# A change to a kernel

A Trainium2 kernel in raw Bass. Each change is traced through the code before it is run; then its result is given, and at the end why.

## The inputs

From the reference program:

~~~python
D_MODEL = 1024
BATCH = 1
SEQ = 256
DEPTH = 2
D_FF = 2816
FFN_HALF = 0.5
DN_HEAD_DIM = 128
DN_HEADS = D_MODEL // 128
DN_WIDTH = DN_HEADS * DN_HEAD_DIM
DN_CONV = 4
DN_CHUNK = 64
SB_HEAD_DIM = 128
SB_HEADS = D_MODEL // 128
SB_WIDTH = SB_HEADS * SB_HEAD_DIM
SB_BLOCK = 128
IN_SIZES = (3 * DN_WIDTH, DN_WIDTH, DN_HEADS, DN_HEADS, SB_WIDTH, SB_WIDTH, SB_WIDTH, D_MODEL, D_MODEL)
N_IN = 4 * DN_WIDTH + 2 * DN_HEADS + 3 * SB_WIDTH + 2 * D_MODEL
RMS_EPS = 1e-6
L2_EPS = 1e-6
HEAD_DIM = 64
MLA_HEADS = 6
MLA_NOPE = 64
MLA_ROPE = 32
MLA_V = 64
MLA_Q_RANK = 256
MLA_KV_RANK = 128
ROPE_THETA = 10000.0
MLA_Q_BLOCK = 128
MOBA_HEADS = 6
MOBA_BLOCK = 256
MOBA_TOPK = 3
MOBA_Q_CHUNK = 32
DIL_PATTERNS = ((128, 1), (512, 4), (2048, 16))
DIL_GROUP_HEADS = 4
DIL_HEADS = DIL_GROUP_HEADS * len(DIL_PATTERNS)
N_ALIBI = DIL_HEADS + MOBA_HEADS
N_BRANCHES = 3
NORM_EPS = 1e-6
NEG_INF = -1e30
MLA_IN = MLA_Q_RANK + MLA_KV_RANK + MLA_ROPE
MLA_OUT = MLA_HEADS * MLA_V
def setup_inputs(seed=0):
    out = dict(first_inputs(seed))
    for name, value in second_inputs(seed + 1).items():
        if name != "x":
            out[name + "_2"] = value
    return out
def setup_inputs(seed=0):
    import zlib
    import numpy as np
    out = dict(_drawn_inputs(seed))
    spreads = {}
    factors = {'ffn1_norm_2': 8.0,
     'mix_norm_2': 8.0,
     'q_norm_2': 8.0,
     'kv_norm_2': 8.0,
     'ffn2_norm_2': 8.0,
     'final_norm_2': 5.171}
    for name, (base, spread) in spreads.items():
        noise = np.random.default_rng([zlib.crc32(name.encode()), seed]).standard_normal(out[name].shape)
        drawn = base * np.exp(spread * noise) if base else spread * noise
        out[name] = jnp.asarray(drawn.astype(out[name].dtype))
    for name, factor in factors.items():
        out[name] = (out[name] * factor).astype(out[name].dtype)
    return out
~~~

## The kernel

This version passes the check below. Parts that the changes do not touch are left out, as marked.

~~~python
from contextlib import ExitStack
import numpy as np
import concourse.bass as bass
from concourse import mybir
F32 = mybir.dt.float32
F32R = mybir.dt.float32r
ACT = mybir.ActivationFunctionType
ALU = mybir.AluOpType
AX = mybir.AxisListType
ds = bass.ds
P = 128
D = 1024
KC = D // P
T = 256
NT = T // P
F = 2816
LAYERS = 2
# ... lines 18 to 24 stand in the diff
def const_table():
    j = np.arange(P)[:, None]
    i = np.arange(P)[None, :]
    parts = {
        "ident": (i == j),
# ... lines 30 to 50 left out
    at, where = 0, {}
# ... lines 52 to 74 left out
OUT1 = [("a", 256 * i) for i in range(1, 4)] + [("out", 0), ("out", 2)] + [("out_half", i) for i in range(4, 8)]
MIX2 = ([("mvr", 0), ("mvr", 1)] + [("mob", 416 + 256 * i) for i in range(3)] + [("cq", 0), ("ckv", 256)]
        + [("dilx" if i in (1, 4) else "dil", 1568 + 256 * i) for i in range(6)] + [("dv", 3104), ("uq", 0), ("kv", 0), ("dv", 3360), ("dv", 3616)]
        + [("gate", 3872 + 256 * i) for i in range(12)])
OUT2 = [("br", 256 * i) for i in range(4)] + [("out", 0), ("out", 2), ("out", 4)] + [("out_half", 6), ("out_half", 7)]
# ... lines 80 to 108 stand in the diff
        loads0 = [a + LAYERS * b for a, b in zip(loads0, loads)]
    return out
def in_layer(block_plan, k, layer):
    phases, n, loads, base0, loads0 = block_plan
    p = phases[k]
    return Phase(layer * n + (base0 + p.base), [layer * loads[s] + (loads0[s] + p.loads[s]) for s in range(RING)],
                 p.items, p.before)
def build(nc, a, consts_dram, out_dram):
    where = const_table()[1]
    ncol = max(b for _, b in where.values())
    with ExitStack() as ctx:
        top = [(nc.sbuf_base + 63) // 64 * 64]
        def put(name, shape, dt=F32, at=None):
            here = top[0] if at is None else at
            t = nc.alloc_sbuf_tensor_at(name, [P] + shape, dt, offset=here)
            size = 4 * int(np.prod(shape))
            if at is None:
                top[0] = (here + size + 63) // 64 * 64
            assert here + size <= nc.sbuf_usable_end, (name, here + size, nc.sbuf_usable_end)
            return t
# ... lines 129 to 137 left out
        rstd = put("rstd", [NT])
# ... lines 139 to 144 left out
        raw = [put(f"raw{s}", [ITEM]) for s in range(RING)]
        w_hi = [put(f"w_hi{s}", [ITEM], F32R) for s in range(RING)]
        w_lo = [put(f"w_lo{s}", [ITEM], F32R) for s in range(RING)]
        xn_at = top[0]
        xn_hi = put("xn_hi", [KC, T], F32R)
# ... lines 150 to 161 stand in the diff
        pair = [b[:, :].rearrange("p (c t) -> p c t", c=2) for b in bank]
        def sem(name):
            return ctx.enter_context(nc.semaphore(name))
        s_const = sem("identity_loaded")
# ... lines 166 to 177 left out
        s_xT = sem("x_transposed")
# ... lines 179 to 181 left out
        loaded = [sem(f"slot{s}_loaded") for s in range(RING)]
        s_hi = sem("item_hi")
        s_lo = sem("item_lo")
# ... lines 185 to 187 left out
        s_used = sem("item_used")
        s_down = sem("way_down")
        s_x = sem("x_updated")
        s_sq = sem("squares")
        s_base = sem("mean_square_part")
        s_root = sem("root_ready")
        s_rstd = sem("rstd_ready")
        s_xhi = sem("normed_hi")
# ... lines 196 to 201 stand in the diff
        s_hlo = sem("hidden_lo")
        s_y = sem("out_ready")
        s_yact = sem("out_ready_act")
        s_stored = sem("stored")
        first = [FFN_LIST, MIX1, OUT1, FFN_LIST]
        second = [FFN_LIST, MIX2, OUT2, FFN_LIST]
        plans = plan(first, second)
# ... lines 209 to 215 left out
        b4 = [b[:, :].rearrange("p (h n) -> p h n", h=4) for b in bank]
        def tok(c):
            return slice(P * c, P * c + P)
# ... lines 219 to 222 left out
        def rows(w):
            return w.rearrange("(k p) n -> p k n", p=P)
        def cols(w, at, n=256):
            return rows(w)[:, :, at:at + n] if isinstance(at, int) else rows(w)[:, :, ds(at, n)]
        def slot_view(t, k, n):
            return t[:, 0:k * n].rearrange("p (k n) -> p k n", k=k)
        def bring(sp, slot, dst, src, free=None):
            sp.lower_val(src.offset * 4)
            if free is not None:
                sp.wait_ge(s_lo, free)
            sp.dma_start(dst, src).then_inc(loaded[slot], 16)
# ... lines 234 to 240 left out
        def split_hi(act, p, j):
            slot, kind = j % RING, p.items[j][0]
            act.wait_ge(loaded[slot], p.loaded(j))
            act.wait_ge(s_used, p.freed(j))
            act.activation(in_order(kind, slot, w_hi), as_loaded(kind, slot), ACT.Copy).then_inc(s_hi, 1)
        def split_lo(dve, p, j):
            slot, kind = j % RING, p.items[j][0]
            dve.wait_ge(s_hi, p.base + (j + 1))
            dve.tensor_tensor(in_order(kind, slot, w_lo), as_loaded(kind, slot),
                              in_order(kind, slot, w_hi).bitcast(F32), ALU.subtract).then_inc(s_lo, 1)
# ... lines 251 to 256 left out
        def product(pe, out, a_hi, a_lo, b_hi, b_lo, start, stop, check=False):
            pe.matmul(out, a_hi, b_hi, start=start, stop=False, skip_group_check=check)
            pe.matmul(out, a_hi, b_lo, start=False, stop=False, skip_group_check=check)
            return pe.matmul(out, a_lo, b_hi, start=False, stop=stop, skip_group_check=check)
        def first_tokens(pe, p, q):
            n = width(p.items[0][0]) // 4
            for t in range(NT):
                for j in range(2):
# ... lines 265 to 267 left out
                    hi, lo = slot_view(w_hi[j], 4, n), slot_view(w_lo[j], 4, n)
# ... lines 269 to 276 left out
                    if t == 1:
                        mm.then_inc(s_used, 1)
        def features(pe, slot, out, in_hi, in_lo, k=KC, n=256, off=0, m=P):
            hi = slot_view(w_hi[slot][:, off:off + k * n], k, n)
            lo = slot_view(w_lo[slot][:, off:off + k * n], k, n)
# ... lines 282 to 286 left out
        def by_tiles(pe, p, j, out, in_hi, in_lo, ready, count):
            slot = j % RING
            pe.wait_ge(s_lo, p.base + (j + 1 + START))
            hi, lo = slot_view(w_hi[slot], KC, 256), slot_view(w_lo[slot], KC, 256)
            for kc in range(KC):
                if kc % 2 == 0:
                    pe.wait_ge(ready, count + (kc // 2 + 1))
# ... lines 294 to 296 left out
            mm.then_inc(s_used, 1)
        def tokens(pe, slot, out, in_hi, in_lo, k=KC, n=256, off=0):
            hi = slot_view(w_hi[slot][:, off:off + k * n], k, n)
            lo = slot_view(w_lo[slot][:, off:off + k * n], k, n)
# ... lines 301 to 305 left out
        def half(n):
            return slice(512 * n, 512 * n + 512)
# ... lines 308 to 311 left out
        def bring_rows(sp, t):
            sp.dma_start(x[:, t, half(0)], a["x"].rearrange("b (t p) d -> p (b t) d", p=P)[:, t, half(0)]
                         ).then_inc(s_xpart[t], 16)
        def bring_right(sp):
            sp.dma_start(x[:, :, half(1)], a["x"].rearrange("b (t p) d -> p (b t) d", p=P)[:, :, half(1)]
                         ).then_inc(s_xpart[2], 16)
        def spread_gain_pe(pe, n):
            pe.wait_ge(s_gain_row, 16)
            pe.matmul(bank[4 + n][:, :], one_row[0:1, :], gain[0:1, half(n)], start=True,
# ... lines 321 to 327 stand in the diff
            if c < 3:
                dve.wait_ge(s_down, 3 * (q - 1) + (c + 1))
            else:
                dve.wait_ge(s_used, done)
            dve.scalar_tensor_tensor(out=x[:, t, half(n)], in0=bank[2 * t + n][:, :], scalar=scale,
                                     in1=x[:, t, half(n)], op0=ALU.mult, op1=ALU.add).then_inc(s_x, 1)
            dve.drain()
        def first_x_dve(dve, q, c, order, done, scale):
            if c < 3:
                dve.wait_ge(s_xpart[c], 16)
            dve.memset(spare[:, START + c:START + c + 1], 0.0).then_inc(s_x, 1)
        def gain_dve(dve, q, c, order):
# ... lines 340 to 345 left out
            dve.tensor_tensor(xg[:, c, :], x[:, t, half(n)], spread, ALU.mult).then_inc(s_xg, 1)
        def low_dve(dve, q, c, order):
            src, hi, lo = turned_x(order, c)
            dve.wait_ge(s_xhi, 4 * q + (c + 1))
            dve.tensor_tensor(lo, src, hi.bitcast(F32), ALU.subtract).then_inc(s_xlo, 1)
        def high_act(act, q, c, order):
            src, hi, _ = turned_x(order, c)
            act.wait_ge(s_xT, 4 * q + (c + 1))
            act.activation(hi, src, ACT.Copy).then_inc(s_xhi, 1)
        def square_act(act, q, t, updates):
            act.wait_ge(s_x, 4 * q + updates)
            act.activation(squared[:, t, :], x[:, t, :], ACT.Square, accum_out=squares[:, t:t + 1])
            act.drain()
        def root_act(act, t):
            act.activation(root[:, t], squares[:, t], ACT.Sqrt, bias=eps_col[:, 0:1],
                           scale=1.0 / D).then_inc(s_root, 1)
        def turn_pe(pe, q, c, order):
# ... lines 363 to 366 left out
            mm.then_inc(s_xT, 1)
# ... lines 368 to 519 left out
        def token_root_act(act, q, t):
            act.wait_ge(s_base, NT * (q // 3) + (t + 1))
            act.activation(root[:, t:t + 1], squares[:, 2 * t + 1:2 * t + 2], ACT.Sqrt, bias=mean_square[:, t:t + 1],
                           scale=1.0 / D).then_inc(s_root, 1)
# ... lines 524 to 541 left out
        def mean_square_dve(dve, q, t):
            dve.wait_ge(s_sq, mixers(q) + (2 * t + 1))
            dve.tensor_scalar(mean_square[:, t:t + 1], squares[:, 2 * t:2 * t + 1], 1.0 / D, EPS, ALU.mult,
                              ALU.add).then_inc(s_base, 1)
        def scaled_gain_dve(dve, q, t):
# ... lines 547 to 550 left out
            dve.drain()
            for n in range(2):
                dve.scalar_tensor_tensor(out=xg[:, 2 * t + n, :], in0=x[:, t, half(n)], scalar=rstd[:, t:t + 1],
                                         in1=gain[:, half(n)], op0=ALU.mult, op1=ALU.mult).then_inc(s_xg, 1)
        def to_mixer_dve(dve, q, p, update, low_of_rows):
# ... lines 556 to 566 left out
            split_lo_half(dve, p, 1, 1, s_lo)
# ... lines 568 to 570 left out
            low_dve(dve, q, 3, BY_ROWS)
            split_lo(dve, p, 2)
            if q == 1:
                vecs_dve(dve)
# ... lines 575 to 587 stand in the diff
                    sp.dma_start(dst[:, k, 0, :], cols(gate_w, gate_at)[:, k, :]).then_inc(signal, 16)
                    sp.dma_start(dst[:, k, 1, :], cols(up_w, up_at)[:, k, :]).then_inc(signal, 16)
                    if signal is s_first:
# ... lines 591 to 799 stand in the diff
        def out_pe(pe, p, j0, ready, count, sizes):
            first = [sum(sizes[:i]) for i in range(len(sizes))]
            last = len(sizes) - 1
            def part(i, kk, t, n):
                slot = (j0 + i) % RING
                hi, lo = slot_view(w_hi[slot], sizes[i], D), slot_view(w_lo[slot], sizes[i], D)
                kc = first[i] + kk
                return product(pe, bank[2 * t + n][:, :], xn_hi[:, kc, tok(t)], xn_lo[:, kc, tok(t)],
                               hi[:, kk, half(n)], lo[:, kk, half(n)], kc == 0, kc == KC - 1, True)
            def item(i):
                pe.wait_ge(s_lo, p.base + (j0 + i + 1 + START))
                pe.wait_ge(ready, count + (first[i] // 2 + 1))
            for i in range(last - 1):
# ... lines 813 to 817 left out
                mm.then_inc(s_used, 1)
            def finish(pe, c, order):
                t, n = order[c]
                for i in (last - 1, last):
# ... lines 822 to 825 left out
                    if c == 3:
                        mm.then_inc(s_used, 1)
# ... lines 828 to 907 left out
        s_blk = sem("blocks_loaded")
# ... lines 909 to 955 left out
        def read_by(j):
            if KINDS1[j] in BY_DVE:
                return s_readv, READ_DVE, sum(k in BY_DVE for k in KINDS1[:j + 1])
            if KINDS1[j] in BY_CONV:
                return s_conv, 12, sum(k in BY_CONV for k in KINDS1[:j + 1])
            return s_read, READ_ACT, sum(k not in BY_DVE + BY_CONV for k in KINDS1[:j + 1])
        def wait_read(engine, l, j):
            signal, per_layer, count = read_by(j)
# ... lines 964 to 970 stand in the diff
                    bring(sp, j % RING, dst, src, free)
                    free = None
        def out_rows(w, slot, kc, n):
            return [(slot_view(slot, n, D), rows(w)[:, kc:kc + n, :])]
        def mixer1_sp(sp, pm, po, l):
# ... lines 976 to 986 left out
            def before(j):
# ... lines 988 to 1074 left out
        def turn_kq_pe(pe, l, n):
            src = (kT, qT)[n // 4]
# ... lines 1077 to 1702 left out
        S = put("scores", [3, 384], at=shared + 79872)
# ... lines 1704 to 2216 left out
        block = ctx.enter_context(nc.Block())
# ... lines 2218 to 2361 left out
~~~

## The check

Each version is built for the chip and then run in the instruction-level simulator with its race detector on. The run must end, and the outputs must be finite and agree with the reference within bounds. A version can fail by a data race, a semaphore race, a deadlock, NaN or inf, wrong values, a read of memory that it has not written, or a refusal by the build. The simulator fills memory that was never written with NaN and refuses most reads of bytes that still belong to an earlier tile.

## Change 1, to the kernel above

~~~diff
--- before.py
+++ after.py
@@ -18,7 +18,7 @@
 UNITS = F // 256
 ITEM = 2048
 RING = 3
-FFN_ITEMS = 3 * UNITS
+HIDDEN_SLOTS = 4
 EPS = 1e-6
 NEG = -1e30
 HEADS = 8
@@ -80,29 +80,66 @@
 def width(kind):
     return {"ba": KC * 16, "mvr": 4 * 416, "ckv": KC * 128, "uq": 2 * 576, "kv": 768, "out_half": D}.get(kind, ITEM)
 def copies(kind):
-    return {"gu": 2, "mvr": 2, "br": 3}.get(kind, 1)
+    return {"g0": 2, "g1": 2, "b11": 2, "b21": 2, "mvr": 2, "br": 3}.get(kind, 1)
 START = RING
+UNIT_PLAN = (("one", 0), ("one", 1), ("two", 2), ("one", 4), ("two", 5), ("one", 7), ("two", 8), ("one", 10))
+ONES = [u for kind, u in UNIT_PLAN if kind == "one"]
+TWOS = [u for kind, u in UNIT_PLAN if kind == "two"]
+def ffn_items():
+    out, behind = [], []
+    for kind, u in UNIT_PLAN:
+        downs = [("dn", w) for w in behind]
+        if kind == "one":
+            out += [("g0", u), ("g1", u)] + downs
+            behind = [u]
+        else:
+            out += [("b11", u)] + downs + [(k, u) for k in ("b21", "t1", "t2", "b22", "t3", "t4")]
+            behind = [u, u + 1]
+    return out + [("dn", w) for w in behind]
+FFN_LIST = ffn_items()
+FFN_ITEMS = len(FFN_LIST)
+FFN_AT = {item: j for j, item in enumerate(FFN_LIST)}
+LOADED_ALONE = ("b22", "t1", "t2", "t3", "t4")
+def split_slots(items):
+    if items is FFN_LIST:
+        return [0, 1, 2, 0, 1] + [(3, 2, 0, 1)[(j - 5) % 4] for j in range(5, len(items))]
+    return [j % RING for j in range(len(items))]
+def raw_slots(items):
+    out, n = [], 0
+    for kind, _ in items:
+        out.append(None if kind in LOADED_ALONE else n % RING)
+        n += kind not in LOADED_ALONE
+    return out
 class Phase:
     def __init__(self, base, loads, items, before):
         self.base, self.loads, self.items, self.before = base, list(loads), items, before
+        self.slots, self.raws = split_slots(items), raw_slots(items)
+    def former(self, j, of):
+        now, then = of(self.items), of(self.before)
+        for i in range(j - 1, -1, -1):
+            if now[i] == now[j]:
+                return i
+        return max((i for i in range(len(then)) if then[i] == now[j]), default=len(then) - 1) - len(then)
     def freed(self, j):
-        if not isinstance(j, int) or j >= RING:
-            return self.base + (j - 2 + START)
-        former = max(i for i in range(self.before) if i % RING == j)
-        return self.base + (former + 1 - self.before + START)
+        return max(self.base + (self.former(j, split_slots) + 1 + START), 1)
+    def raw_freed(self, j):
+        i = self.former(j, raw_slots)
+        if i >= 0 and self.items[i][0] == "b21":
+            i = self.items.index(("b22", self.items[i][1]))
+        return self.base + (i + 1 + START)
     def loaded(self, j):
-        s = j % RING
-        return 16 * (self.loads[s] + sum(copies(self.items[i][0]) for i in range(s, j + 1, RING)))
+        s = self.raws[j]
+        return 16 * (self.loads[s] + sum(copies(self.items[i][0]) for i in range(j + 1) if self.raws[i] == s))
     def after(self):
-        return [self.loads[s] + sum(copies(k) for k, _ in self.items[s::RING]) for s in range(RING)]
-FFN_LIST = [("gu", 0)] * 4 + [("dn", 0)] + [("gu", 0), ("gu", 0), ("dn", 0)] * (UNITS - 2) + [("dn", 0)]
+        return [self.loads[s] + sum(copies(k) for (k, _), at in zip(self.items, self.raws) if at == s)
+                for s in range(RING)]
 def plan(first, second):
     out = []
     base0, loads0 = 0, [0] * RING
     for lists in (first, second):
         base, loads, phases = 0, [0] * RING, []
         for k, items in enumerate(lists):
-            phases.append(Phase(base, loads, items, len(lists[k - 1])))
+            phases.append(Phase(base, loads, items, lists[k - 1]))
             loads, base = phases[-1].after(), base + len(items)
         out.append((phases, base, loads, base0, loads0))
         base0 += LAYERS * base
@@ -150,12 +187,21 @@
         xn_lo = put("xn_lo", [KC, T], F32R)
         shared = top[0]
         gate_act = put("gate_act", [NT, 256], at=shared)
-        hidden = put("hidden", [NT, 256], at=shared + 2048)
-        hid_hi = [put(f"hid_hi{u}", [2, T], F32R, at=shared + 4096 + 2048 * u) for u in range(2)]
-        hid_lo = [put(f"hid_lo{u}", [2, T], F32R, at=shared + 8192 + 2048 * u) for u in range(2)]
-        xg = put("x_gained", [4, 512], at=shared + 12288)
-        squared = put("x_squared", [NT, D], at=shared + 20480)
-        vrows = put("vrows", [4, P], at=shared + 28672)
+        hidden = [put(f"hidden{u}", [NT, 256], at=shared + 2048 + 2048 * u) for u in range(2)]
+        hid_hi = [put(f"hid_hi{u}", [2, T], F32R, at=shared + 6144 + 2048 * u) for u in range(2)]
+        hid_lo = [put(f"hid_lo{u}", [2, T], F32R, at=shared + 10240 + 2048 * u) for u in range(2)]
+        vrows = put("vrows", [4, P], at=shared + 14336)
+        mix_hi = [put(f"x_mixed{i}_hi", [4, P], F32R, at=shared + 16384 + 2048 * i) for i in range(4)]
+        mix_lo = [put(f"x_mixed{i}_lo", [4, P], F32R, at=shared + 24576 + 2048 * i) for i in range(4)]
+        p1, p5, u2, u3 = (put(name, [512], at=shared + 32768 + 2048 * i)
+                          for i, name in enumerate(("product1", "product5", "sum2", "sum3")))
+        b12, b22, t14, t2 = (put(name, [ITEM], at=shared + 40960 + 8192 * i)
+                             for i, name in enumerate(("block12", "block22", "sum_t1_t4", "sum_t2")))
+        w_hi.append(put("w_hi3", [ITEM], F32R, at=shared + 73728))
+        w_lo.append(put("w_lo3", [ITEM], F32R, at=shared + 81920))
+        xg = put("x_gained", [4, 512], at=shared + 57344)
+        squared = put("x_squared", [NT, D], at=shared + 65536)
+        mixed = [put(f"x_mixed{i}", [4, P], at=shared + 65536 + 2048 * i) for i in range(4)]
         C = {k: consts[:, lo:hi] for k, (lo, hi) in where.items()}
         ident, ones = C["ident"], C["ones"]
         bank = [ctx.enter_context(nc.psum_tensor(f"bank{b}", [P, 512], F32)) for b in range(8)]
@@ -196,6 +242,15 @@
         s_xlo = sem("normed_lo")
         s_gact = sem("gate_activated")
         s_gu = sem("gate_up_first_tokens")
+        s_block12 = sem("block12_loaded")
+        s_block22 = sem("block22_loaded")
+        s_sums = sem("weight_sums")
+        s_copied = sem("products_copied")
+        s_outs = sem("outputs_summed")
+        s_xcopy = sem("x_block_copied")
+        s_xsum = sem("x_blocks_mixed")
+        s_xsumhi = sem("x_mixed_hi")
+        s_xsumlo = sem("x_mixed_lo")
         s_hid = [sem(f"hidden_ready{t}") for t in range(NT)]
         s_hT = sem("hidden_transposed")
         s_hhi = sem("hidden_hi")
@@ -321,7 +376,7 @@
                       stop=True).then_inc(s_gain_spread, 1)
         def bring_gain(sp, p, row):
             sp.lower_val(row.offset * 4)
-            sp.wait_ge(s_lo, p.freed(0))
+            sp.wait_ge(s_lo, p.raw_freed(0))
             sp.dma_start(gain[:, :], row.partition_broadcast(P)).then_inc(s_gain, 16)
         def update_dve(dve, q, c, order, done, scale):
             t, n = order[c]
@@ -575,13 +630,27 @@
         def ffn_sp(sp, p, f, gain_row, gate_w, gate_at, up_w, up_at, down_w):
             if f:
                 bring_gain(sp, p, gain_row)
-            def gate_up(slot, u, h, j):
-                dst = raw[slot][:, :].rearrange("p (k s n) -> p k s n", k=4, s=2)
-                k = slice(4 * h, 4 * h + 4)
-                bring(sp, slot, dst[:, :, 0, :], cols(gate_w, u * 256 + gate_at)[:, k, :], p.freed(j))
-                bring(sp, slot, dst[:, :, 1, :], cols(up_w, u * 256 + up_at)[:, k, :])
-            def way_down(slot, u, j):
-                bring(sp, slot, slot_view(raw[slot], 2, D), rows(down_w)[:, ds(u * 2, 2), :], p.freed(j))
+            def block(dst, k, u, free, done):
+                at = dst[:, :].rearrange("p (k s n) -> p k s n", k=4, s=2)
+                k = slice(4 * k, 4 * k + 4)
+                sp.lower_val(gate_w.offset * 4)
+                sp.wait_ge(s_lo, free)
+                sp.dma_start(at[:, :, 0, :], cols(gate_w, u * 256 + gate_at)[:, k, :]).then_inc(done, 16)
+                sp.dma_start(at[:, :, 1, :], cols(up_w, u * 256 + up_at)[:, k, :]).then_inc(done, 16)
+            def gate_up(kind, u, h):
+                j = FFN_AT[kind, u]
+                block(raw[p.raws[j]], h, u, p.raw_freed(j), loaded[p.raws[j]])
+            def way_down(u):
+                j = FFN_AT["dn", u]
+                bring(sp, p.raws[j], slot_view(raw[p.raws[j]], 2, D), rows(down_w)[:, 2 * u:2 * u + 2, :], p.raw_freed(j))
+            def other_blocks(u):
+                former = u - 3
+                if former in TWOS:
+                    free12, free22 = FFN_AT["t3", former], FFN_AT["b22", former]
+                else:
+                    free12 = free22 = FFN_AT["g1", 1]
+                block(b12, 0, u + 1, p.base + (free12 + 1 + START), s_block12)
+                block(b22, 1, u + 1, p.base + (free22 + 1 + START), s_block22)
             if f == 0:
                 dst = raw[0][:, :].rearrange("p (k s n) -> p k s n", k=4, s=2)
                 for k, signal in ((slice(0, 2), s_first), (slice(2, 4), loaded[0])):
@@ -591,209 +660,415 @@
                         bring_rows(sp, 1)
                 bring_right(sp)
             else:
-                gate_up(0, 0, 0, 0)
-            gate_up(1, 0, 1, 1)
-            with sp.Fori(1, UNITS, 1) as u:
-                gate_up(2, u, 0, u * 3 - 1)
-                gate_up(0, u, 1, u * 3)
-                way_down(1, u - 1, u * 3 + 1)
-            way_down(2, UNITS - 1, FFN_ITEMS - 1)
+                gate_up("g0", 0, 0)
+            gate_up("g1", 0, 1)
+            behind = [0]
+            for kind, u in UNIT_PLAN[1:]:
+                if kind == "one":
+                    gate_up("g0", u, 0)
+                    gate_up("g1", u, 1)
+                    way_down(behind[0])
+                    if u + 1 in TWOS:
+                        other_blocks(u + 1)
+                    if len(behind) > 1:
+                        way_down(behind[1])
+                    behind = [u]
+                else:
+                    gate_up("b11", u, 0)
+                    way_down(behind[0])
+                    gate_up("b21", u, 1)
+                    behind = [u, u + 1]
+            way_down(UNITS - 1)
         def by_rows(f):
             return f % 2 == 0
         def turned_before(f):
             return f * UNITS + (f + 1) // 2
         def gate_bank(u):
-            return 6 if isinstance(u, int) and u == 0 else 4
+            return 6 if u == 0 else 4
+        HIDE_ORDER = [at for kind, u in UNIT_PLAN
+                      for at in ([(u, 0), (u, 1)] if kind == "one" else [(u, 0), (u + 1, 0), (u + 1, 1), (u, 1)])]
+        def gate_done(f, u, t):
+            return f * UNITS * 2 + HIDE_ORDER.index((u, t)) + 1
+        def hide_done(f, u, t):
+            return f * UNITS + [v for v, tt in HIDE_ORDER if tt == t].index(u) + 1
+        COPIES = ("p1", "p5")
+        SUMS = ("t1", "t2", "t3", "t4")
+        OUTS = ("u2", "c12", "u3", "c22", "c21")
+        MIXED = (0, 2, 1, 3)
+        def count(kinds, f, u, kind):
+            return len(kinds) * (len(TWOS) * f + TWOS.index(u)) + (kinds.index(kind) + 1)
+        def mixed_count(f, i):
+            return 4 * f + MIXED.index(i) + 1
         def ffn_pe(pe, p, q, f):
             early, rows_first, h0 = f == 0, by_rows(f), turned_before(f)
             in_halves = early or behind_mixer(q)
-            def gate_up(u, h, t, j, slot, first):
-                if first:
-                    pe.wait_ge(s_xlo, 4 * q + (2 * h + t + 1))
-                elif h == 0 and not (isinstance(u, int) and u == 1):
-                    pe.wait_ge(s_hid[t], f * UNITS + u)
-                hi, lo = slot_view(w_hi[slot], 4, 512), slot_view(w_lo[slot], 4, 512)
-                for k in range(4):
-                    if in_halves and first and t == 0 and k == 2:
-                        pe.wait_ge(s_lo, p.base + (j + 1 + START))
-                    mm = product(pe, bank[(6 if first else 4) + t][:, :], xn_hi[:, 4 * h + k, tok(t)], xn_lo[:, 4 * h + k, tok(t)],
-                                 hi[:, k, :], lo[:, k, :], h == 0 and k == 0, h == 1 and k == 3)
-                if t == 1:
-                    mm.then_inc(s_used, 1)
-                elif h == 1:
-                    mm.then_inc(s_gu, 1)
-            def both(u, h, j, slot, first=False):
+            def item(kind, u):
+                j = FFN_AT[kind, u]
+                pe.wait_ge(s_lo, p.base + (j + 1 + START))
+                return p.slots[j]
+            def bank_free(u, t):
+                kind, before = UNIT_PLAN[UNIT_PLAN.index(("one", u)) - 1] if ("one", u) in UNIT_PLAN else ("one", u - 1)
+                if kind == "two":
+                    pe.wait_ge(s_outs, count(OUTS, f, before, ("u3", "c21")[t]))
+                elif before:
+                    pe.wait_ge(s_hid[t], hide_done(f, before, t))
+            def both(u, h, first=False):
+                j = FFN_AT[("g0", "g1")[h], u]
+                slot = p.slots[j]
                 if early and first:
                     pe.wait_ge((s_first_lo, s_second_half)[h], 1)
                 elif in_halves and first:
                     pe.wait_ge(s_late_lo, 2 * (q // 3) + h + 1)
                 else:
                     pe.wait_ge(s_lo, p.base + (j + 1 + START))
+                hi, lo = slot_view(w_hi[slot], 4, 512), slot_view(w_lo[slot], 4, 512)
                 for t in range(NT):
-                    gate_up(u, h, t, j, slot, first)
+                    if first:
+                        pe.wait_ge(s_xlo, 4 * q + (2 * h + t + 1))
+                    elif h == 0:
+                        bank_free(u, t)
+                    for k in range(4):
+                        if in_halves and first and t == 0 and k == 2:
+                            pe.wait_ge(s_lo, p.base + (j + 1 + START))
+                        mm = product(pe, bank[gate_bank(u) + t][:, :], xn_hi[:, 4 * h + k, tok(t)],
+                                     xn_lo[:, 4 * h + k, tok(t)], hi[:, k, :], lo[:, k, :], h == 0 and k == 0,
+                                     h == 1 and k == 3)
+                    if t == 1:
+                        mm.then_inc(s_used, 1)
+                    elif h == 1:
+                        mm.then_inc(s_gu, 1)
                     if first and h == 0 and t == 0:
                         turn_pe(pe, q, 2, BY_HALVES)
                     if first and h == 0 and t == in_halves:
                         turn_pe(pe, q, 3, BY_HALVES)
-            def turn_hidden(u, par, some=(0, 1)):
+            def block_product(kind, u, b, left_hi, left_lo, start):
+                slot = item(kind, u)
+                hi, lo = slot_view(w_hi[slot], 4, 512), slot_view(w_lo[slot], 4, 512)
+                for k in range(4):
+                    mm = product(pe, bank[b][:, :], left_hi(k), left_lo(k), hi[:, k, :], lo[:, k, :], start and k == 0,
+                                 k == 3, True)
+                mm.then_inc(s_used, 1)
+            def x_block(t, h):
+                return (lambda k: xn_hi[:, 4 * h + k, tok(t)]), (lambda k: xn_lo[:, 4 * h + k, tok(t)])
+            def x_mixed(i):
+                pe.wait_ge(s_xsumlo, mixed_count(f, i))
+                return (lambda k: mix_hi[i][:, k, :]), (lambda k: mix_lo[i][:, k, :])
+            def turn_hidden(u, some=(0, 1)):
+                par = u % 2
                 for t in some:
-                    pe.wait_ge(s_hid[t], f * UNITS + (u + 1))
+                    pe.wait_ge(s_hid[t], hide_done(f, u, t))
                 for kk in range(2):
                     for t in some:
                         mm = pe.transpose(bank[6 + par][:, 256 * kk + P * t:256 * kk + P * t + P],
-                                          hidden[:, t, P * kk:P * kk + P], ident)
+                                          hidden[par][:, t, P * kk:P * kk + P], ident)
                 mm.then_inc(s_hT, 1)
-            def down(kk, t, n, slot, par, start, stop):
+            def down(u, kk, t, n, stop):
+                slot, par = p.slots[FFN_AT["dn", u]], u % 2
                 hi, lo = slot_view(w_hi[slot], 2, D), slot_view(w_lo[slot], 2, D)
                 return product(pe, bank[2 * t + n][:, :], hid_hi[par][:, kk, tok(t)], hid_lo[par][:, kk, tok(t)],
-                               hi[:, kk, half(n)], lo[:, kk, half(n)], start, stop, True)
-            def down_half(kk, slot, par, start=False):
+                               hi[:, kk, half(n)], lo[:, kk, half(n)], u == 0 and kk == 0, stop, True)
+            def down_half(u, kk):
+                if kk == 0:
+                    pe.wait_ge(s_hlo, h0 + u + 1)
+                    item("dn", u)
                 for t in range(NT):
                     for n in range(2):
-                        mm = down(kk, t, n, slot, par, start, False)
-                return mm
-            def unit(u, par, start=False):
-                both(u, 0, u * 3 - 1, 2)
-                if start:
-                    turn_hidden(0, 0)
-                both(u, 1, u * 3, 0)
-                pe.wait_ge(s_hlo, u + h0)
-                pe.wait_ge(s_lo, p.base + (u * 3 + (2 + START)))
-                down_half(0, 1, 1 - par, start)
-                turn_hidden(u, par)
-                down_half(1, 1, 1 - par).then_inc(s_used, 1)
-            def last_by_rows(u):
-                both(u, 0, u * 3 - 1, 2)
-                both(u, 1, u * 3, 0)
-                turn_hidden(u, 0, (0,))
-                pe.wait_ge(s_hlo, h0 + u)
-                pe.wait_ge(s_lo, p.base + (u * 3 + (2 + START)))
+                        mm = down(u, kk, t, n, False)
+                if kk == 1:
+                    mm.then_inc(s_used, 1)
+            def one(u, behind):
+                both(u, 0)
+                if u == 1:
+                    turn_hidden(0)
+                    pe.wait_ge(s_xsum, 4 * f + 4)
+                if len(behind) == 2:
+                    turn_hidden(behind[0])
+                    turn_hidden(behind[1])
+                both(u, 1)
+                if len(behind) == 2:
+                    down_half(behind[0], 0)
+                    down_half(behind[0], 1)
+                if u == UNITS - 1 and rows_first:
+                    last_by_rows(behind[-1])
+                    return
+                down_half(behind[-1], 0)
+                turn_hidden(u)
+                down_half(behind[-1], 1)
+            def two(u, behind):
+                pe.wait_ge(s_hid[0], hide_done(f, behind, 0))
+                block_product("b11", u, 4, *x_block(0, 0), True)
+                down_half(behind, 0)
+                down_half(behind, 1)
+                pe.wait_ge(s_copied, count(COPIES, f, u, "p1"))
+                block_product("b21", u, 4, *x_block(0, 1), False)
+                pe.wait_ge(s_hid[1], hide_done(f, behind, 1))
+                block_product("t1", u, 5, *x_mixed(0), True)
+                pe.wait_ge(s_hid[0], hide_done(f, u, 0))
+                block_product("t2", u, 4, *x_mixed(1), True)
+                pe.wait_ge(s_copied, count(COPIES, f, u, "p5"))
+                block_product("b22", u, 5, *x_mixed(3), False)
+                pe.wait_ge(s_outs, count(OUTS, f, u, "u2"))
+                block_product("t3", u, 4, *x_mixed(2), False)
+                pe.wait_ge(s_outs, count(OUTS, f, u, "c12"))
+                block_product("t4", u, 5, *x_block(1, 1), True)
+            def last_by_rows(behind):
+                turn_hidden(UNITS - 1, (0,))
+                pe.wait_ge(s_hlo, h0 + behind + 1)
+                item("dn", behind)
                 for kk in range(2):
                     for n in range(2):
-                        down(kk, 0, n, 1, 1, False, False)
-                pe.wait_ge(s_hlo, h0 + u + 1)
-                turn_hidden(u, 0, (1,))
+                        down(behind, kk, 0, n, False)
+                pe.wait_ge(s_hlo, h0 + UNITS)
+                turn_hidden(UNITS - 1, (1,))
             def finish_by_rows(pe, c, order, between):
                 t, n = order[c]
                 if c == 0:
-                    pe.wait_ge(s_lo, p.base + (FFN_ITEMS + START))
+                    item("dn", UNITS - 1)
                 if c == 2:
                     for kk in range(2):
                         for m in range(2):
-                            mm = down(kk, t, m, 1, 1, False, False)
+                            mm = down(UNITS - 2, kk, t, m, False)
                     mm.then_inc(s_used, 1)
                     pe.wait_ge(s_hlo, h0 + UNITS + 1)
                 if c == 3:
                     between()
                 for kk in range(2):
-                    mm = down(kk, t, n, 2, 0, False, kk == 1)
+                    mm = down(UNITS - 1, kk, t, n, kk == 1)
                 mm.then_inc(s_down if c < 3 else s_used, 1)
             def finish(pe, c, order):
                 if c == 0:
                     pe.wait_ge(s_hlo, h0 + UNITS)
-                    pe.wait_ge(s_lo, p.base + (FFN_ITEMS + START))
+                    item("dn", UNITS - 1)
                 t, n = order[c]
                 for kk in range(2):
-                    mm = down(kk, t, n, 2, 0, False, kk == 1)
+                    mm = down(UNITS - 1, kk, t, n, kk == 1)
                 mm.then_inc(s_down if c < 3 else s_used, 1)
-            both(0, 0, 0, 0, True)
-            both(0, 1, 1, 1, True)
-            unit(1, 1, True)
-            unit(2, 0)
-            with pe.Fori(3, UNITS - 2 if rows_first else UNITS, 2) as u:
-                unit(u, 1)
-                unit(u + 1, 0)
-            if rows_first:
-                unit(UNITS - 2, 1)
-                last_by_rows(UNITS - 1)
-                return finish_by_rows
-            return finish
+            both(0, 0, True)
+            both(0, 1, True)
+            behind = [0]
+            for kind, u in UNIT_PLAN[1:]:
+                if kind == "one":
+                    one(u, behind)
+                    behind = [u]
+                else:
+                    two(u, behind[0])
+                    behind = [u, u + 1]
+            return finish_by_rows if rows_first else finish
         def ffn_act(act, p, q, f):
+            h0 = turned_before(f)
+            def hi(kind, u):
+                j = FFN_AT[kind, u]
+                if kind in LOADED_ALONE:
+                    src = {"t1": t14, "t2": t2, "b22": b22, "t3": b12, "t4": t14}[kind]
+                    if kind == "b22":
+                        act.wait_ge(s_block22, 32 * (len(TWOS) * f + TWOS.index(u) + 1))
+                    else:
+                        act.wait_ge(s_sums, count(SUMS, f, u, kind))
+                else:
+                    src = raw[p.raws[j]]
+                    act.wait_ge(loaded[p.raws[j]], p.loaded(j))
+                act.wait_ge(s_used, p.freed(j))
+                act.activation(w_hi[p.slots[j]][:, :], src[:, :], ACT.Copy).then_inc(s_hi, 1)
+            def gate(u, t, src, dst):
+                act.activation(dst, src, ACT.Silu, scale=rstd[:, t:t + 1]).then_inc(s_gact, 1)
             def gates(u):
-                for t in range(NT):
-                    if t == 0:
-                        act.wait_ge(s_gu, f * UNITS + (u + 1))
-                    else:
-                        act.wait_ge(s_used, p.base + ((1 if isinstance(u, int) and u == 0 else u * 3) + (1 + START)))
-                    act.activation(gate_act[:, t, :], bank[gate_bank(u) + t][:, 0:256], ACT.Silu,
-                                   scale=rstd[:, t:t + 1]).then_inc(s_gact, 1)
-            h0 = turned_before(f)
-            def hi_hidden(u, par):
-                act.wait_ge(s_hT, u + (h0 + 1))
+                act.wait_ge(s_gu, f * len(ONES) + ONES.index(u) + 1)
+                gate(u, 0, bank[gate_bank(u)][:, 0:256], gate_act[:, 0, :])
+                act.wait_ge(s_used, p.base + (FFN_AT["g1", u] + 1 + START))
+                gate(u, 1, bank[gate_bank(u) + 1][:, 0:256], gate_act[:, 1, :])
+            def hi_hidden(u):
+                par = u % 2
+                act.wait_ge(s_hT, h0 + u + 1)
                 act.activation(hid_hi[par][:, :, :], pair[6 + par], ACT.Copy).then_inc(s_hhi, 1)
             def hi_hidden_rows(t):
                 act.wait_ge(s_hT, h0 + UNITS + t)
                 act.activation(hid_hi[0][:, :, tok(t)], pair[6][:, :, tok(t)], ACT.Copy).then_inc(s_hhi, 1)
-            def next_hi(j, slot, n_loaded):
-                act.wait_ge(loaded[slot], n_loaded)
-                act.wait_ge(s_used, p.freed(j))
-                act.activation(w_hi[slot][:, :], raw[slot][:, :], ACT.Copy).then_inc(s_hi, 1)
-            L = p.loads
-            next_hi(3, 0, (L[0] + 4) * 16)
+            def copy_product(kind, u, after, dst, b):
+                act.wait_ge(s_used, p.base + (FFN_AT[after, u] + 1 + START))
+                act.activation(dst[:, :], bank[b][:, :], ACT.Copy).then_inc(s_copied, 1)
+            def mixed_hi(i):
+                act.wait_ge(s_xsum, mixed_count(f, i))
+                act.activation(mix_hi[i][:, :, :], mixed[i][:, :, :], ACT.Copy).then_inc(s_xsumhi, 1)
+            def one(u, behind, then):
+                for w in behind:
+                    hi_hidden(w)
+                if then is None:
+                    hi("dn", u)
+                elif then == "two":
+                    hi("b11", u + 1)
+                gates(u)
+                if then == "two":
+                    hi("dn", u)
+                    hi("b21", u + 1)
+                    hi_hidden(u)
+                    hi("t1", u + 1)
+                elif by_rows(f):
+                    hi_hidden_rows(0)
+                else:
+                    hi_hidden(u)
+            def two(u):
+                copy_product("p1", u, "b11", p1, 4)
+                hi("t2", u)
+                act.wait_ge(s_used, p.base + (FFN_AT["b21", u] + 1 + START))
+                gate(u, 0, bank[4][:, 0:256], gate_act[:, 0, :])
+                hi("b22", u)
+                hi("t3", u)
+                copy_product("p5", u, "t1", p5, 5)
+                hi("t4", u)
+                hi("g0", u + 2)
+                act.wait_ge(s_outs, count(OUTS, f, u, "c12"))
+                gate(u + 1, 0, u2[:, 0:256], u2[:, 0:256])
+                hi("g1", u + 2)
+                act.wait_ge(s_outs, count(OUTS, f, u, "c22"))
+                gate(u + 1, 1, p5[:, 0:256], p5[:, 0:256])
+                hi("dn", u)
+                act.wait_ge(s_outs, count(OUTS, f, u, "c21"))
+                gate(u, 1, u3[:, 0:256], u3[:, 0:256])
+                hi("dn", u + 1)
+            act.wait_ge(s_xT, 4 * q + 4)
+            act.activation(p1[:, :], bank[2][:, :], ACT.Copy).then_inc(s_xcopy, 1)
+            hi("g1", 1)
             act.wait_ge(s_rstd, 1 + 2 * (q // 3) + (q % 3) // 2)
             gates(0)
-            next_hi(4, 1, (L[1] + 3) * 16)
-            hi_hidden(0, 0)
-            def unit(u, par, last=False):
-                if not last:
-                    next_hi(u * 3 + 2, 2, (L[2] + (u + 1) * 2) * 16)
+            hi("dn", 0)
+            for i in MIXED:
+                mixed_hi(i)
+            hi_hidden(0)
+            for (before, _), (kind, u), (then, _) in zip(UNIT_PLAN, UNIT_PLAN[1:], UNIT_PLAN[2:] + ((None, 0),)):
+                if kind == "one":
+                    one(u, (u - 2, u - 1) if before == "two" else (), then)
                 else:
-                    next_hi(FFN_ITEMS - 1, 2, (L[2] + 2 * UNITS - 1) * 16)
-                gates(u)
-                if not last:
-                    next_hi(u * 3 + 3, 0, (L[0] + (u + 2) * 2) * 16)
-                if last and by_rows(f):
-                    hi_hidden_rows(0)
-                else:
-                    hi_hidden(u, par)
-                if not last:
-                    next_hi(u * 3 + 4, 1, (L[1] + (u + 3)) * 16)
-            with act.Fori(1, UNITS - 2, 2) as u:
-                unit(u, 1)
-                unit(u + 1, 0)
-            unit(UNITS - 2, 1)
-            unit(UNITS - 1, 0, True)
+                    two(u)
             return hi_hidden_rows
         def ffn_dve(dve, p, q, f):
-            def lo(j, slot):
+            h0 = turned_before(f)
+            def lo(kind, u):
+                j = FFN_AT[kind, u]
+                if kind in LOADED_ALONE:
+                    src = {"t1": t14, "t2": t2, "b22": b22, "t3": b12, "t4": t14}[kind]
+                else:
+                    src = raw[p.raws[j]]
                 dve.wait_ge(s_hi, p.base + (j + 1))
-                dve.tensor_tensor(w_lo[slot][:, :], raw[slot][:, :], w_hi[slot][:, :].bitcast(F32),
+                dve.tensor_tensor(w_lo[p.slots[j]][:, :], src[:, :], w_hi[p.slots[j]][:, :].bitcast(F32),
                                   ALU.subtract).then_inc(s_lo, 1)
-            def hide(u, t):
-                dve.wait_ge(s_gact, (f * UNITS + u) * 2 + (t + 1))
-                dve.scalar_tensor_tensor(out=hidden[:, t, :], in0=bank[gate_bank(u) + t][:, 256:512], scalar=rstd[:, t:t + 1],
-                                         in1=gate_act[:, t, :], op0=ALU.mult, op1=ALU.mult).then_inc(s_hid[t], 1)
-            h0 = turned_before(f)
+            def hide(u, t, up, gate):
+                dve.wait_ge(s_gact, gate_done(f, u, t))
+                dve.scalar_tensor_tensor(out=hidden[u % 2][:, t, :], in0=up, scalar=rstd[:, t:t + 1], in1=gate,
+                                         op0=ALU.mult, op1=ALU.mult).then_inc(s_hid[t], 1)
+            def hide_from_bank(u, t):
+                hide(u, t, bank[gate_bank(u) + t][:, 256:512], gate_act[:, t, :])
             def lo_hidden_rows(t):
                 dve.wait_ge(s_hhi, h0 + UNITS + t)
                 dve.tensor_tensor(hid_lo[0][:, :, tok(t)], pair[6][:, :, tok(t)], hid_hi[0][:, :, tok(t)].bitcast(F32),
                                   ALU.subtract).then_inc(s_hlo, 1)
-            def lo_hidden(u, par):
-                dve.wait_ge(s_hhi, u + (h0 + 1))
+            def lo_hidden(u):
+                par = u % 2
+                dve.wait_ge(s_hhi, h0 + u + 1)
                 dve.tensor_tensor(hid_lo[par][:, :, :], pair[6 + par], hid_hi[par][:, :, :].bitcast(F32),
                                   ALU.subtract).then_inc(s_hlo, 1)
-            def unit(u, par, last=False):
-                lo(u * 3 + 2, 2)
-                hide(u, 0)
-                hide(u, 1)
-                if not last:
-                    lo(u * 3 + 3, 0)
-                if last and by_rows(f):
+            def blocks_loaded(u):
+                return 32 * (len(TWOS) * f + TWOS.index(u) + 1)
+            def low_done(kind, u):
+                dve.wait_ge(s_lo, p.base + (FFN_AT[kind, u] + 1 + START))
+            def sum_t1(u):
+                j = FFN_AT["b11", u]
+                if u - 3 in TWOS:
+                    low_done("t4", u - 3)
+                dve.wait_ge(s_block12, blocks_loaded(u))
+                dve.wait_ge(loaded[p.raws[j]], p.loaded(j))
+                dve.tensor_tensor(t14[:, :], b12[:, :], raw[p.raws[j]][:, :], ALU.subtract).then_inc(s_sums, 1)
+            def sum_t2(u):
+                dve.wait_ge(s_block22, blocks_loaded(u))
+                dve.wait_ge(s_sums, count(SUMS, f, u, "t1"))
+                if u - 3 in TWOS:
+                    low_done("t2", u - 3)
+                dve.tensor_tensor(t2[:, :], b22[:, :], t14[:, :], ALU.subtract).then_inc(s_sums, 1)
+            def sum_t3(u):
+                dve.tensor_tensor(b12[:, :], b22[:, :], b12[:, :], ALU.subtract).then_inc(s_sums, 1)
+            def sum_t4(u):
+                j = FFN_AT["b21", u]
+                dve.wait_ge(s_sums, count(SUMS, f, u, "t2"))
+                low_done("t1", u)
+                dve.tensor_tensor(t14[:, :], t2[:, :], raw[p.raws[j]][:, :], ALU.subtract).then_inc(s_sums, 1)
+            def used(kind, u):
+                dve.wait_ge(s_used, p.base + (FFN_AT[kind, u] + 1 + START))
+            def mix(i, in0, in1, op):
+                dve.tensor_tensor(mixed[i][:, :, :], in0, in1, op).then_inc(s_xsum, 1)
+            def mixed_lo(i):
+                dve.wait_ge(s_xsumhi, mixed_count(f, i))
+                dve.tensor_tensor(mix_lo[i][:, :, :], mixed[i][:, :, :], mix_hi[i][:, :, :].bitcast(F32),
+                                  ALU.subtract).then_inc(s_xsumlo, 1)
+            def mix_x():
+                x21 = p1[:, :].rearrange("p (k t) -> p k t", k=4)
+                dve.wait_ge(s_xcopy, f + 1)
+                mix(0, b4[3], x21, ALU.add)
+                mix(2, b4[0], x21, ALU.subtract)
+                dve.wait_ge(s_xsum, mixed_count(f, 0))
+                mix(1, mixed[0][:, :, :], b4[0], ALU.subtract)
+                dve.drain()
+                mix(3, b4[1], mixed[1][:, :, :], ALU.subtract)
+            def one(u, behind, then):
+                if len(behind) == 2:
+                    lo_hidden(behind[0])
+                    lo("dn", behind[1])
+                    lo_hidden(behind[1])
+                if then is None:
+                    lo("dn", u)
+                else:
+                    sum_t1(u + 1)
+                    lo("b11", u + 1)
+                hide_from_bank(u, 0)
+                hide_from_bank(u, 1)
+                if then == "two":
+                    lo("dn", u)
+                    sum_t2(u + 1)
+                    lo_hidden(u)
+                    lo("b21", u + 1)
+                    sum_t3(u + 1)
+                    lo("t1", u + 1)
+                elif by_rows(f):
                     lo_hidden_rows(0)
                 else:
-                    lo_hidden(u, par)
-                if not last:
-                    lo(u * 3 + 4, 1)
-            lo(3, 0)
-            hide(0, 0)
-            hide(0, 1)
-            lo(4, 1)
-            lo_hidden(0, 0)
-            with dve.Fori(1, UNITS - 2, 2) as u:
-                unit(u, 1)
-                unit(u + 1, 0)
-            unit(UNITS - 2, 1)
-            unit(UNITS - 1, 0, True)
+                    lo_hidden(u)
+            def two(u):
+                lo("t2", u)
+                sum_t4(u)
+                hide(u, 0, bank[4][:, 256:512], gate_act[:, 0, :])
+                lo("b22", u)
+                lo("t3", u)
+                used("t2", u)
+                dve.wait_ge(s_copied, count(COPIES, f, u, "p1"))
+                dve.tensor_tensor(u2[:, :], bank[4][:, :], p1[:, :], ALU.add).then_inc(s_outs, 1)
+                lo("t4", u)
+                used("b22", u)
+                dve.wait_ge(s_outs, count(OUTS, f, u, "u2"))
+                dve.tensor_tensor(u2[:, :], bank[5][:, :], u2[:, :], ALU.add).then_inc(s_outs, 1)
+                lo("g0", u + 2)
+                used("t3", u)
+                dve.tensor_tensor(u3[:, :], bank[4][:, :], p1[:, :], ALU.add).then_inc(s_outs, 1)
+                dve.wait_ge(s_copied, count(COPIES, f, u, "p5"))
+                dve.wait_ge(s_outs, count(OUTS, f, u, "u3"))
+                dve.tensor_tensor(p5[:, :], p5[:, :], u3[:, :], ALU.add).then_inc(s_outs, 1)
+                used("t4", u)
+                dve.tensor_tensor(u3[:, :], u3[:, :], bank[5][:, :], ALU.subtract).then_inc(s_outs, 1)
+                lo("g1", u + 2)
+                hide(u + 1, 0, u2[:, 256:512], u2[:, 0:256])
+                hide(u + 1, 1, p5[:, 256:512], p5[:, 0:256])
+                hide(u, 1, u3[:, 256:512], u3[:, 0:256])
+                lo("dn", u)
+            lo("g1", 1)
+            hide_from_bank(0, 0)
+            hide_from_bank(0, 1)
+            mix_x()
+            lo("dn", 0)
+            for i in MIXED:
+                mixed_lo(i)
+            lo_hidden(0)
+            for (before, _), (kind, u), (then, _) in zip(UNIT_PLAN, UNIT_PLAN[1:], UNIT_PLAN[2:] + ((None, 0),)):
+                if kind == "one":
+                    one(u, (u - 2, u - 1) if before == "two" else (u - 1,), then)
+                else:
+                    two(u)
             def update(dve, q, c, order):
                 update_dve(dve, q, c, order, p.base + (FFN_ITEMS + START), 0.5)
             return update, lo_hidden_rows
@@ -964,7 +1239,7 @@
             engine.wait_ge(signal, l * per_layer + count)
         def bring_phase(sp, p, parts, before=None):
             for j, (kind, arg) in enumerate(p.items):
-                free = p.freed(j)
+                free = p.raw_freed(j)
                 if before is not None:
                     before(j)
                 for dst, src in parts(kind, arg, raw[j % RING]):
~~~

### Trace

1. Hunks in order.
   - Constants: `HIDDEN_SLOTS` replaces the fixed `FFN_ITEMS`.
   - Plan: `UNIT_PLAN`, `FFN_LIST`, separate `slots` (w_hi/w_lo, four in the FFN) and `raws` (three), plus `freed`, `raw_freed` and `loaded`.
   - Layout: hidden becomes two buffers; mixed x, p1/p5/u2/u3, b12/b22/t14/t2 and w_hi3/w_lo3 are added; xg and squared move.
   - Nine semaphores are added.
   - `bring_gain` and `bring_phase` use `raw_freed`.
   - `ffn_sp`, `ffn_pe`, `ffn_act` and `ffn_dve` are unrolled, with seven-product blocks for unit pairs 2/3, 5/6 and 8/9.

2. List arithmetic. Units 0 and 1 give 2+3 items, each pair gives 8, units 4, 7 and 10 give 4 each, and the tail gives 1: 2+3+24+12+1 = 42. Slots are j=5→3, 6→2, 7→0, 8→1, 9→3, 12→1, 13→3, 38→2, 39→0, 40→1, 41→3. Raws are b11(2)→2, dn1→0, b21(2)→1, g0(4)→2, g1(4)→0, dn2→1, dn3→2, b11(5)→0. There are 27 raw loads, a multiple of 3, and `raw_slots` starts the next phase at raw 0.

3. Do the counts at phase borders hold? In the first phase, slot 0 has former 39-42=-3, so `freed` is 1; slot 1 gives 2; slot 2 gives 0, lifted to 1 by `max(..., 1)`. After an OUT list without slot 3, j=5 takes the default -1: all of the previous phase used. `max` needs an integer base; `f % 2 == 0` and `if f:` branch in Python on the FFN number, which points to an unrolled layer loop. The call sites are left out.

4. Do split orders match the list? ACT runs g1(1), dn0, b11(2), dn1, b21, t1, t2, b22, t3, t4, g0(4), g1(4), dn2, dn3, b11(5). DVE runs the same order, with dn3 in `one(4)`. PE's `s_used` order is b11, dn1, b21, t1, t2, b22, t3, t4, then g0, g1, dn2, dn3. All agree with FFN_LIST, so the counts name the intended items.

5. Algebra. mixed0=x21+x22, mixed1=mixed0-x11, mixed2=x11-x21, mixed3=x12-mixed1. t1=B12-B11, t2=B22-t1, t3=B22-B12, t4=t2-B21. Bank 4 holds x11·B11 (copied to p1), then adds x12·B21: C11. Bank 5 holds mixed0·t1 (copied to p5), then adds mixed3·B22. Bank 4 restarts with mixed1·t2; u2 = that + p1; c12 = bank 5 + u2. t3 adds mixed2·t3; u3 = bank 4 + p1; c22 = p5+u3; c21 = u3 - x22·t4. These are the correct block outputs. rstd is applied per token afterwards, so mixing token blocks before it is sound.

6. Are accumulation groups broken? b21, b22 and t3 start with `False`, each continuing the group in its own bank; t2 and t4 start with `True` after `s_outs`/`s_hid` waits. Downs use banks 0-3 and hidden transposes use 6/7, so no flag clears a foreign group. Every new VectorE instruction has at most one PSUM tensor (`b4[3]` with p1, `bank[5]` with u2), as the Trainium skill's PSUM page demands.

7. Bank reuse, pair 2. PE's b21 waits `s_copied` p1; t2 waits hidden (2,0); b22 waits p5; t3 waits u2; t4 waits c12; g0(4) waits u3 for bank 4 and c21 for bank 5. Units 7 and 10 likewise have a pair in front. Unit 1 has no wait, but unit 0 used banks 6/7.

8. Gate and hide counts. The order is (u,0),(u+1,0),(u+1,1),(u,1) on both engines. For t=1 the units run 0,1,3,2,4, and `hide_done` indexes that. `s_gu` counts the five ONES. `s_hT` runs in unit order, with the extra increment for rows unchanged.

9. Raw and sum buffers. Is raw of b21 freed while `sum_t4` still reads it? dn2 (raw 1) has former j=7, and `raw_freed` replaces it with b22, j=10; `lo("b22")` stands after `sum_t4` on DVE, and that line closes it. b12 is reloaded after lo t3, b22 after lo b22. t14 is rewritten by `sum_t4` after `low_done("t1", u)` and by `sum_t1(5)` after lo t4. t2 waits lo t2 of the former pair. `sum_t3` works in place at equal addresses.

10. Overlaps in bytes from shared. hidden 2048-6144, hid_hi to 10240, hid_lo to 14336, vrows to 16384, mix_hi to 24576, mix_lo to 32768, p1..u3 to 40960, b12 to 49152, b22 to 57344, t14 (= xg) to 65536, t2 (= squared = mixed) to 73728, slot 3 to 90112. xg is last read by the transposes; `sum_t1` comes after `s_xcopy`, which follows `s_xT` 4q+4. t2 is first written after `mixed_lo`, which waited for ACT's reads. Squared is written on ACT ahead of the x copy.

11. Banks 0-3 as x source: PE waits `s_xsum, 4 * f + 4` before the first down. `mix(1)` waits mixed0's count 4f+1; `mix(3)` follows `dve.drain()`. p1's later overwrite in `two(2)` is ordered through that same PE wait.

12. ACT's copy of bank 2 waits only `s_xT`. Could DVE's `low_dve` still read bank 2? Nothing printed orders the two reads. The skill's PSUM page says read with read on one bank also collides on silicon. They change no bytes, and by then ACT must first finish the later `high_act` calls. This stays a residual risk, since the intervening lines are left out.

13. hid_hi reuse: turns 2 and 3 in `one(4)` follow down 0 and 1; turn 4 follows down 2, which waited for `lo_hidden(2)`. hidden[0] for unit 4 is written after `s_gu`, incremented after turns 2 and 3.

14. Deadlock, pair 2. hi g0(4) needs t2 used; t2 needs hide (2,0), which needs lo t2 and lo t1; all stand earlier. c12 needs b22 used, which needs p5 copied, ahead of ACT's wait on c12. t4 needs lo t4, before c12 on DVE. hi dn3 needs t4 used. SP's `other_blocks(5)` waits lo t3, j=11, which needs no later load. The chain moves. In the last unit, `last_by_rows(9)` waits h0+10, then h0+11, both supplied.

15. Space: w_lo3 ends at 90112, while the printed scores buffer ends at 84480. The total cannot be formed. Early mixer loads into the enlarged area are also in left-out lines.

16. Weighing: no printed line gives a certain fault. The riskiest new accesses are `sum_t4`'s read of the b21 raw slot, closed by the b22 substitution in `raw_freed`, and the bank 2 copy, closed against writers by `s_xT` and `s_xsum`. The forecast is a pass, with the remaining doubt on step 12 and unseen users of the shared area.

Verdict before the run: it passes the check (chance of passing: 69 in 100).

### Result

The version failed with a data race.

~~~text
PsumBankConflict: PSUM bank conflict (core 0): Activation READ(bank2) and the earlier DVE READ(bank2) both use PSUM bank 2, partitions 0-31, and nothing orders them: the earlier instruction is DVE instruction #582 and engine Activation is only synchronized with DVE instructions through #581.
Prior Instruction I-23059 : DVE TensorTensor wait:S[normed_hi]>=14 out=[dt.float32r@xn_lo_74_set+128:[[2048, 128], [256, 4], [1, 128]]] in=[dt.float32@bank2_set:[[512, 128], [1, 512]], dt.float32@xn_hi_73_set+128:[[2048, 128], [256, 4], [1, 128]]] op=AluOpType.subtract  update:S[normed_lo]++1
Current Instruction I-19383 : ACT Activation wait:S[x_transposed]>=16 out=[dt.float32@product1_91_set:[[512, 128], [1, 512]]] in=[dt.float32@bank2_set:[[512, 128], [1, 512]], 0, 1, 0] func=ActivationFunctionType.Copy  update:S[x_block_copied]++1
~~~

## Trying a fix

Step 12 found it: ACT's Activation into product1, waiting only x_transposed >= 16 (q=3), reads bank2 unordered with DVE #582, `low_dve`'s c=1 subtract behind normed_hi >= 14. The repair must supply that subtract's completion: normed_lo at 4q+2, before the copy.

~~~diff
--- before.py
+++ after.py
@@ -927,4 +927,5 @@
                 hi("dn", u + 1)
             act.wait_ge(s_xT, 4 * q + 4)
+            act.wait_ge(s_xlo, 4 * q + 2)
             act.activation(p1[:, :], bank[2][:, :], ACT.Copy).then_inc(s_xcopy, 1)
             hi("g1", 1)
~~~

`s_xlo` at 4q+2 includes the c=1 subtract, so ACT's copy follows DVE's bank 2 read; keeping `s_xT` preserves the later ordering. With `in_halves` true, PE already passes that count before turn 3, so the change matters where `in_halves` is false. The subtract needs only earlier `high_act` work, likely before `ffn_act`, so no cycle is expected. A hidden overlap of the enlarged shared area with mixer buffers is the main remaining doubt. Chance of passing: 69 in 100.

The patched version passed the check.

The run confirms that the count 4q+2 closes the reported pair without a deadlock; the patched version was not run on a chip. The patch cures the fault at the copy and keeps all of the change. It gives up only the overlap of that copy with the c = 1 subtraction. The place of the `high_act` calls before `ffn_act` rests on left-out lines.

## Why change 1 failed

Two engines may not use one PSUM bank on the same partitions with nothing ordering them, reads included; the rule is in the message and on the Trainium skill's PSUM page. Before the change, the printed ACT read in `high_act` raised `s_xhi`, on which `low_dve` waits. On a chip an actual overlap raises `PSUM_COLLISION` and mostly returns wrong data.

The trace in hindsight. Step 12 went wrong in its weighing. It asked about this exact pair, found "Nothing printed orders the two reads", and then waved it off: "They change no bytes". It had just cited the rule that reads against reads collide, and the same page says colliding readers mostly get wrong data. It also leaned on later `high_act` calls, which delay ACT but wait only on `s_xT`, never on DVE.

Following `s_xT` back through `ffn_pe` would have shown the gap, although the body of `turn_pe` is partly left out; the message confirms that no other wait closes it. With `in_halves` true, block 3 is turned after the `s_xlo` 4q+2 wait, which covers the bank 2 subtraction. With it false, block 3 is turned after the wait for 4q+1 and before the one for 4q+2, so these waits do not make `s_xT` vouch for that subtraction. Step 16 then counted the copy as "closed against writers", although a second reader was the open risk.

Step 11 is right about PE's `s_xsum` wait, but that wait guards later matmuls into the banks, not this read.

To carry over. When a change adds an access to a PSUM bank that another engine also uses on the same 32-partition quadrant, find what orders it against each of that engine's accesses, reads included. A producer's semaphore orders a new reader behind an earlier one on an engine other than the producer's only if, on every branch, the producer had waited for that earlier access, directly or through another wait, before the increment.
